# A change to a kernel

A Trainium2 kernel in Tile for eight cores. Each change is traced through the code before it is run; then its result is given, and at the end why.

## The inputs

From the reference program:

~~~python
D_MODEL = 1024
BATCH = 1
SEQ = 256
DEPTH = 1
N_MEM = 256
EPS = 1e-6
GLA_HEADS = 4
GLA_DK = D_MODEL // 16
GLA_DV = D_MODEL // 8
GLA_RANK = 16
GLA_GATE_NORMALIZER = 16.0
GLA_CHUNK = 64
MOBA_HEADS = 4
MOBA_DH = D_MODEL // 16
MOBA_BLOCK = 256
MOBA_TOPK = 3
MOBA_QBLOCK = 128
MEM_HEADS = 4
MEM_DH = D_MODEL // 16
GLA_QK_W = GLA_HEADS * GLA_DK
GLA_V_W = GLA_HEADS * GLA_DV
MOBA_W = MOBA_HEADS * MOBA_DH
MEM_W = MEM_HEADS * MEM_DH
D_MIX = GLA_V_W + MOBA_W + MEM_W
IN_SPLITS = (GLA_QK_W, GLA_QK_W, GLA_V_W, GLA_V_W, GLA_RANK, MOBA_W, MOBA_W, MOBA_W, MEM_W)
D_IN = sum(IN_SPLITS)
N_GROUPS = 4
EXPERTS_PER_GROUP = 8
N_EXPERTS = N_GROUPS * EXPERTS_PER_GROUP
MOE_TOPK = 2
MOE_FF = D_MODEL // 2
MOE_BLOCK = 128
kernel_name = 'hymba_gla_moba_mem_hmoe_layer'
_drawn_inputs = setup_float32
def setup_float32(seed: int = 0) -> dict:
    key = jax.random.key(0)
    ks = jax.random.split(key, 24)
    L = DEPTH
    def nrm(k, shape, fan_in):
        return jax.random.normal(k, shape, jnp.float32) * fan_in ** -0.5
    def gain(k, shape):
        return 1.0 + 0.02 * jax.random.normal(k, shape, jnp.float32)
    return {
        'x': jax.random.normal(ks[0], (BATCH, SEQ, D_MODEL), jnp.float32),
        'mem': jax.random.normal(ks[1], (BATCH, N_MEM, D_MODEL), jnp.float32),
        'attn_norm_g': gain(ks[2], (L, D_MODEL)),
        'mem_norm_g': gain(ks[3], (L, D_MODEL)),
        'w_in': nrm(ks[4], (L, D_MODEL, D_IN), D_MODEL),
        'w_gla_gk': nrm(ks[5], (L, GLA_RANK, GLA_QK_W), GLA_RANK),
        'b_gla_gk': 0.1 * jax.random.normal(ks[6], (L, GLA_QK_W), jnp.float32),
        'gla_out_norm_g': gain(ks[7], (L, GLA_DV)),
        'moba_q_norm_g': gain(ks[8], (L, MOBA_DH)),
        'moba_k_norm_g': gain(ks[9], (L, MOBA_DH)),
        'w_mem_kv': nrm(ks[10], (L, D_MODEL, 2 * MEM_W), D_MODEL),
        'mem_q_norm_g': gain(ks[11], (L, MEM_DH)),
        'mem_k_norm_g': gain(ks[12], (L, MEM_DH)),
        'w_out': nrm(ks[13], (L, D_MIX, D_MODEL), D_MIX),
        'ffn_norm_g': gain(ks[14], (L, D_MODEL)),
        'w_router_group': nrm(ks[15], (L, D_MODEL, N_GROUPS), D_MODEL),
        'b_router_group': 0.01 * jax.random.normal(ks[16], (L, N_GROUPS), jnp.float32),
        'w_router_expert': nrm(ks[17], (L, N_GROUPS, D_MODEL, EXPERTS_PER_GROUP), D_MODEL),
        'b_router_expert': 0.01 * jax.random.normal(ks[18], (L, N_GROUPS, EXPERTS_PER_GROUP), jnp.float32),
        'w_gate': nrm(ks[19], (L, N_EXPERTS, D_MODEL, MOE_FF), D_MODEL),
        'w_up': nrm(ks[20], (L, N_EXPERTS, D_MODEL, MOE_FF), D_MODEL),
        'w_down': nrm(ks[21], (L, N_EXPERTS, MOE_FF, D_MODEL), MOE_FF),
    }
def setup_float32(seed=0):
    import zlib
    import numpy as np
    out = dict(_drawn_inputs(seed))
    spreads = {}
    factors = {'mem_norm_g': 8.0,
     'gla_out_norm_g': 25.131,
     'moba_q_norm_g': 29.929,
     'moba_k_norm_g': 29.432,
     'mem_q_norm_g': 8.0,
     'mem_k_norm_g': 8.0,
     'b_router_group': 62.178,
     'b_router_expert': 25.006,
     'b_gla_gk': 2.903,
     'ffn_norm_g': 8.0}
    for name, (base, spread) in spreads.items():
        noise = np.random.default_rng([zlib.crc32(name.encode()), seed]).standard_normal(out[name].shape)
        drawn = base * np.exp(spread * noise) if base else spread * noise
        out[name] = jnp.asarray(drawn.astype(out[name].dtype))
    for name, factor in factors.items():
        out[name] = (out[name] * factor).astype(out[name].dtype)
    return out
def setup_inputs():
    return {k: jnp.asarray(v).astype(jnp.bfloat16) for k, v in setup_float32(0).items()}
~~~

## The kernel

This version passes the check below. Parts that the changes do not touch are left out, as marked.

~~~python
import numpy as np
import concourse.bass as bass
from concourse import mybir
F32 = mybir.dt.float32
BF = mybir.dt.bfloat16
U8 = mybir.dt.uint8
ALU = mybir.AluOpType
ACT = mybir.ActivationFunctionType
AX = mybir.AxisListType
EPS = 1e-6
NEG = -1.0e30
G8 = [list(range(8))]
def input_shard_spec():
    ax = ("core_a", "core_b", "hbm")
    return {
        "w_gate": (None, ax),
        "w_up": (None, ax),
        "w_down": (None, ax),
    }
def kernel(tc, ins, outs):
    nc = tc.nc
    V, S, P, T = nc.vector, nc.scalar, nc.gpsimd, nc.tensor
# ... lines 23 to 25 left out
    NS = mybir.DependencyInfo(mybir.DependencyClass.NoSync, mybir.DependencyReason.DATA)
    SY = mybir.DependencyInfo(mybir.DependencyClass.Sync, mybir.DependencyReason.DATA)
    def behind(later, earlier):
        tc.add_manual_dep(later.ins, earlier.ins.name, NS, reason="order")
    with tc.sbuf_pool(name="sb", bufs=1) as sb, tc.psum_pool(name="pp", bufs=8) as pp:
        def ps(shape, dt=F32, name="ps"):
            return pp.tile(shape, dt, name=name, tag="bank")
        cur = [sb]
        def st(shape, dt, name):
            return cur[0].tile(shape, dt, name=name, tag=name)
        def flat(a):
            return a.rearrange("p a b -> p (a b)")
        x_sb = st([128, 2, 1024], BF, "x_sb")
        gst = st([16, 128], BF, "gst")
        S.dma_start(out=x_sb[:, 0], in_=ins["x"][0, 0:128])
        nc.sync.dma_start(out=x_sb[:, 1], in_=ins["x"][0, 128:256])
        S.dma_start(out=gst[0:8], in_=ins["attn_norm_g"][0].rearrange("(k p) -> k p", k=8))
        S.dma_start(out=gst[8:16], in_=ins["mem_norm_g"][0].rearrange("(k p) -> k p", k=8))
        pid = nc.partition_id()
        S.preload_act_table_set("natural_log_exp_and_others")
        dum = st([128, 512], BF, "dum")
# ... lines 47 to 51 left out
        ident = st([128, 128], F32, "ident")
        P.memset(ident[:], 0.0)
        P.affine_select(out=ident[:], in_=ident[:], pattern=[[-1, 128]], compare_op=ALU.not_equal, fill=1.0, base=0, channel_multiplier=1)
        identb = st([128, 128], BF, "identb")
# ... lines 56 to 59 left out
        P.affine_select(out=trib[:], in_=onesb[:], pattern=[[1, 128]], compare_op=ALU.is_gt, fill=0.0, base=0, channel_multiplier=-1)
        iot = st([128, 32], F32, "iot")
        P.iota(iot[:], pattern=[[1, 32]], base=1000, channel_multiplier=0, allow_small_or_imprecise_dtypes=True)
        bmask = st([128, 4], F32, "bmask")
        P.memset(bmask[:], 1.0)
        P.affine_select(out=bmask[:], in_=bmask[:], pattern=[[-32, 4]], compare_op=ALU.is_ge, fill=0.0, base=0, channel_multiplier=1)
        P.affine_select(out=bmask[:], in_=bmask[:], pattern=[[32, 4]], compare_op=ALU.is_ge, fill=0.0, base=31, channel_multiplier=-1)
        dps = ps([128, 512], F32, "dps")
        def warm(n):
            return [T.matmul(dps[:], lhsT=dum[:, 0:128], rhs=dum[:], start=True, stop=True) for _ in range(n)]
        warm(11)
        gtp = ps([128, 16], BF, "gtp")
        T.transpose(gtp[:], gst[:], identb[0:16, 0:16])
        gT = st([128, 16], F32, "gT")
        V.tensor_copy(gT[:], gtp[:])
        xsh = st([128, 2, 2, 64], BF, "xsh")
        xs8 = st([128, 2, 128], BF, "xs8")
        for t in range(2):
            V.tensor_copy(xsh[:, t], x_sb[:, t].rearrange("p (b r j) -> p b r j", b=2, r=8)[:, :, bass.ds(pid, 1), :].rearrange("p b o j -> p b (o j)"))
            V.tensor_copy(xs8[:, t], x_sb[:, t].rearrange("p (d k) -> p d k", k=8)[:, :, bass.ds(pid, 1)].rearrange("p d o -> p (d o)"))
        x8p = ps([128, 256], BF, "x8p")
        for t in range(2):
            T.transpose(x8p[:, 128 * t:128 * t + 128], xs8[:, t], identb[:])
        x8T = st([128, 256], BF, "x8T")
        V.tensor_copy(x8T[:], x8p[:])
        def rsqrt(o, v, scale, name):
            ln = st(list(v.shape), F32, name + "_ln")
            S.activation(ln[:], v, ACT.Ln, bias=epst[0:v.shape[0], 0:1], scale=scale)
            S.activation(o, ln[:], ACT.Exp, scale=-0.5)
        junk = st([128, 1024], BF, "junk")
        junk2 = st([128, 1024], BF, "junk2")
        def stats(src, name):
            ss = st([128, 2], F32, name + "ss")
            S.activation(junk[:], src[:, 0], ACT.Square, accum_out=ss[:, 0:1])
            V.scalar_tensor_tensor(junk2[:], src[:, 1], 1.0, src[:, 1], ALU.mult, ALU.mult, accum_out=ss[:, 1:2])
            return ss
        def diag(ss, name):
            rs = st([128, 2], F32, name + "rs")
            rsqrt(rs[:], ss[:], 1.0 / 1024, name)
            dh = [st([128, 128], BF, name + "dh%d" % t) for t in range(2)]
            dl = [st([128, 128], BF, name + "dl%d" % t) for t in range(2)]
            for t in range(2):
                V.tensor_scalar(dh[t][:], identb[:], rs[:, t:t + 1], None, ALU.mult)
            for t in range(2):
                V.scalar_tensor_tensor(dl[t][:], ident[:], rs[:, t:t + 1], dh[t][:], ALU.mult, ALU.subtract)
            return dh, dl
        class NT:
            def __init__(self, src, dd, goff, name):
                self.src, self.dd, self.goff = src, dd, goff
                self.hi = [st([128, 256], BF, name + "h%d" % k) for k in range(8)]
                self.lo = [st([128, 256], BF, name + "l%d" % k) for k in range(8)]
            def part(self, b):
                tp = ps([128, 2, 256], F32, "tp")
                for kk in range(2):
                    k = 2 * b + kk
                    for t in range(2):
                        for i in range(2):
                            T.matmul(tp[:, kk, 128 * t:128 * t + 128], lhsT=self.src[:, t, 128 * k:128 * k + 128], rhs=self.dd[i][t][:], start=i == 0, stop=i == 1)
                for kk in range(2):
                    k = 2 * b + kk
                    g = gT[:, self.goff + k:self.goff + k + 1]
                    S.activation(self.hi[k][:], tp[:, kk], ACT.Copy, scale=g)
                    V.scalar_tensor_tensor(self.lo[k][:], tp[:, kk], g, self.hi[k][:], ALU.mult, ALU.subtract)
        msg1 = st([128, 8, 256], BF, "msg1")
        msgl = st([128, 2, 36], F32, "msgl")
        brb = st([128, 36], BF, "brb")
        gh_b = st([128, 2, 64], BF, "gh_b")
        def w_in(c0, n):
            return ins["w_in"][0, :, bass.ds(c0, n)].rearrange("(k p) c -> p k c", p=128)
        def proj_T(pt, W, nt, k):
            for i, a in enumerate((nt.hi, nt.lo)):
                T.matmul(pt, lhsT=W[:, k], rhs=a[k][:], start=(k == 0 and i == 0), stop=(k == 7 and i == 1))
        def proj_tok(pt, W, nt, t):
            for k in range(8):
                for i, a in enumerate((nt.hi, nt.lo)):
                    T.matmul(pt, lhsT=a[k][:, 128 * t:128 * t + 128], rhs=W[:, k], start=(k == 0 and i == 0), stop=(k == 7 and i == 1))
        class Router:
            def load(self):
                self.wrg = st([128, 8, 4], BF, "wrg")
                self.wre = st([128, 4, 64], BF, "wre")
                self.gf = st([128, 8], BF, "gf")
                nc.sync.dma_start(out=self.wrg[:], in_=ins["w_router_group"][0].rearrange("(p k) g -> p k g", k=8))
                nc.sync.dma_start(out=self.wre[:], in_=ins["w_router_expert"][0].rearrange("g (p k) e -> p g (k e)", k=8))
                nc.sync.dma_start(out=self.gf[:], in_=ins["ffn_norm_g"][0].rearrange("(p k) -> p k", k=8))
            def prep(self):
                self.wrh = st([128, 8, 36], BF, "wrh")
                self.wrl = st([128, 8, 36], BF, "wrl")
                wf = st([128, 8, 36], F32, "wf")
                gf = st([128, 8], F32, "gff")
                P.tensor_copy(gf[:], self.gf[:])
                P.tensor_tensor(wf[:, :, 0:4], self.wrg[:], gf[:].unsqueeze(2).to_broadcast([128, 8, 4]), ALU.mult)
                for g in range(4):
                    P.tensor_tensor(wf[:, :, 4 + 8 * g:12 + 8 * g], self.wre[:, g].rearrange("p (k e) -> p k e", k=8), gf[:].unsqueeze(2).to_broadcast([128, 8, 8]), ALU.mult)
                P.tensor_copy(self.wrh[:], wf[:])
                P.tensor_tensor(self.wrl[:], wf[:], self.wrh[:], ALU.subtract)
                self.own = [st([128, 36], BF, "wown%d" % i) for i in range(2)]
                for i, w in enumerate((self.wrh, self.wrl)):
                    P.tensor_copy(self.own[i][:], w[:, bass.ds(pid, 1), :].rearrange("p o c -> p (o c)"))
            def fold(self, wor, evac):
                wtp = ps([128, 8, 128], BF, "wtp")
                wv8 = wor[:].rearrange("p (d k) -> p d k", k=8)
                for k in range(8):
                    T.transpose(wtp[:, k], wv8[:, :, k], identb[:])
                self.wt = st([128, 8, 128], BF, "wt")
                evac(self.wt[:], wtp[:])
            def combine(self):
                wcp = ps([128, 36], F32, "wcp")
                for k in range(8):
                    for i, w in enumerate((self.wrh, self.wrl)):
                        T.matmul(wcp[:], lhsT=self.wt[:, k], rhs=w[:, k], start=(k == 0 and i == 0), stop=(k == 7 and i == 1))
                self.wc = st([128, 36], F32, "wc")
                V.tensor_copy(self.wc[:], wcp[:])
            def logits(self, mx):
                lgp = ps([128, 2, 36], F32, "lgp")
                for t in range(2):
                    tt = slice(128 * t, 128 * t + 128)
                    for i in range(2):
                        T.matmul(lgp[:, t], lhsT=x8T[:, tt], rhs=self.own[i][:], start=i == 0, stop=False)
                    T.matmul(lgp[:, t], lhsT=mx[:, tt], rhs=self.wc[:], start=False, stop=True)
                V.tensor_copy(msgl[:], lgp[:])
        def out_proj(mb, wor):
            m5 = msg1[:].rearrange("p r (t b j) -> p r t b j", t=2, b=2)
            for t in range(2):
                for b in range(2):
                    po = ps([128, 512], F32, "po")
                    T.matmul(po[:], lhsT=mb[:, 128 * t:128 * t + 128], rhs=wor[:, 512 * b:512 * b + 512], start=True, stop=True)
                    (V.tensor_copy if b else S.copy)(m5[:, :, t, b], po[:].rearrange("p (r j) -> p r j", r=8))
        with tc.If(pid < 4) as cmp, tc.sbuf_pool(name="arm_a", bufs=1) as cur[0]:
            h = pid % 4
            wqk = st([128, 8, 128], BF, "wqk")
            wv = st([128, 8, 128], BF, "wv")
            wrr = st([128, 8, 128], BF, "wrr")
            wor = st([128, 1024], BF, "wor")
            wgk_b = st([16, 128], BF, "wgk_b")
            bgk_b = st([128, 1], BF, "bgk_b")
            gob = st([128, 1], BF, "gob")
            rt = Router()
            nc.sync.dma_start(out=wlr[:, :, 0:16], in_=ins["w_in"][0, :, 1536:1552].rearrange("(k p) c -> p k c", p=128))
            nc.sync.dma_start(out=wqk[:, :, 0:64], in_=w_in(h * 64, 64))
            nc.sync.dma_start(out=wqk[:, :, 64:128], in_=w_in(h * 64 + 256, 64))
            nc.sync.dma_start(out=wv[:], in_=w_in(h * 128 + 512, 128))
            nc.sync.dma_start(out=wor[:], in_=ins["w_out"][0, bass.ds(h * 128, 128)])
            nc.sync.dma_start(out=wrr[:], in_=w_in(h * 128 + 1024, 128))
            for i in range(2):
                S.dma_start(out=wgk_b[:, 64 * i:64 * i + 64], in_=ins["w_gla_gk"][0, :, bass.ds(h * 64, 64)])
            rt.load()
            for i in range(2):
                nc.sync.dma_start(out=bgk_b[64 * i:64 * i + 64], in_=ins["b_gla_gk"][0, bass.ds(h * 64, 64)].unsqueeze(1))
            nc.sync.dma_start(out=gob[:], in_=ins["gla_out_norm_g"][0].unsqueeze(1))
            sgn = st([128, 1], F32, "sgn")
            lnq = st([128, 1], F32, "lnq")
# ... lines 211 to 216 left out
            maskf = st([128, 128], F32, "maskf")
            P.affine_select(out=maskf[:], in_=onesf[:, 0:128], pattern=[[1, 128]], compare_op=ALU.is_ge, fill=0.0, base=0, channel_multiplier=-1)
            mask = st([128, 2, 128], U8, "mask")
            for t in range(2):
                P.tensor_copy(mask[:, t], maskf[:])
            am = st([128, 2, 128], F32, "am")
            P.memset(am[:], 0.0)
            rep = st([16, 4, 32], BF, "rep")
            P.tensor_copy(rep[:], identb[0:16, 0:32].unsqueeze(1).to_broadcast([16, 4, 32]))
            bgk = st([128, 1], F32, "bgk")
            gobf = st([128, 1], F32, "gobf")
            P.tensor_copy(bgk[:], bgk_b[:])
            P.tensor_copy(gobf[:], gob[:])
            rt.prep()
            nt = NT(x_sb, diag(stats(x_sb, "x"), "x"), 0, "x")
            for b in range(4):
                nt.part(b)
            gkp = ps([128, 128], F32, "gkp")
            T.matmul(gkp[:], lhsT=rep[:].rearrange("p a b -> p (a b)"), rhs=wgk_b[:], start=True, stop=True)
            wgk = st([128, 128], F32, "wgk")
            V.tensor_copy(wgk[:], gkp[:])
            lrp = ps([128, 256], F32, "lrp")
            qkp = ps([128, 256], F32, "qkp")
            def lr(k0):
                for i, a in enumerate((nt.hi, nt.lo)):
                    for g in range(4):
                        T.matmul(lrp[32 * g:32 * g + 32], lhsT=wlr[:, k0 + g], rhs=a[k0 + g][:], start=(k0 == 0 and i == 0), stop=(k0 == 4 and i == 1), tile_position=(0, 32 * g))
            for k in range(4):
                proj_T(qkp[:], wqk, nt, k)
            lr(0)
            for k in range(4, 7):
                proj_T(qkp[:], wqk, nt, k)
            lr(4)
            proj_T(qkp[:], wqk, nt, 7)
            lrT = st([128, 256], F32, "lrT")
            V.tensor_copy(lrT[:], lrp[:])
            vp = ps([128, 2, 128], F32, "vp")
            proj_tok(vp[:, 0], wv, nt, 0)
            zp = ps([128, 256], F32, "zp")
            T.matmul(zp[:], lhsT=wgk[:], rhs=lrT[:], start=True, stop=True)
            za = st([128, 256], F32, "za")
            zm = st([128, 256], F32, "zm")
            S.activation(za[:], zp[:], ACT.Abs, bias=bgk[:, 0:1])
            V.tensor_scalar(zm[:], zp[:], bgk[:, 0:1], 0.0, ALU.add, ALU.min)
            ze = st([128, 256], F32, "ze")
# ... lines 262 to 296 left out
            sp = ps([64, 128], F32, "sp")
            T.matmul(sp[:], lhsT=kt[:], rhs=v[:, 0], start=True, stop=True)
            sst = st([64, 128], F32, "sst")
            S.activation(sst[:], sp[:], ACT.Copy, scale=fx[:, 0:1])
            op = ps([128, 256], F32, "op")
            T.matmul(op[:, 0:128], lhsT=v[:, 0], rhs=am[:, 0], start=True, stop=True)
            T.matmul(op[:, 128:256], lhsT=v[:, 1], rhs=am[:, 1], start=True, stop=False)
            T.matmul(op[:, 128:256], lhsT=sst[:], rhs=qd[:, 1], start=False, stop=True)
            V.scalar_tensor_tensor(sg[:], rp[:], gobf[:, 0:1], sg[:], ALU.mult, ALU.mult)
            rt.fold(wor, S.copy)
            rt.combine()
            sqo = st([128, 256], F32, "sqo")
            S.activation(sqo[:], op[:], ACT.Square)
            osp = ps([128, 256], F32, "osp")
            T.matmul(osp[:], lhsT=onesf[:, 0:128], rhs=sqo[:], start=True, stop=True)
            osg = st([128, 256], F32, "osg")
            V.tensor_tensor(osg[:], op[:], sg[:], ALU.mult)
            ors = st([128, 256], F32, "ors")
            rsqrt(ors[:], osp[:], 1.0 / 128, "ors")
            mx = st([128, 256], F32, "mx")
            mb = st([128, 256], BF, "mb")
            V.tensor_tensor(mb[:], osg[:], ors[:], ALU.mult)
            P.tensor_tensor(mx[:], osg[:], ors[:], ALU.mult)
            out_proj(mb, wor)
            rt.logits(mx)
        with cmp.Else(), tc.sbuf_pool(name="arm_b", bufs=1) as cur[0]:
            h = pid % 4
            mem_sb = st([128, 2, 1024], BF, "mem_sb")
            wq2 = st([128, 8, 128], BF, "wq2")
            wkk = st([128, 8, 64], BF, "wkk")
            wvv = st([128, 8, 64], BF, "wvv")
            wmk = st([128, 8, 64], BF, "wmk")
            wmv = st([128, 8, 64], BF, "wmv")
            wor = st([128, 1024], BF, "wor")
            rt = Router()
            for t in range(2):
                nc.sync.dma_start(out=mem_sb[:, t], in_=ins["mem"][0, 128 * t:128 * t + 128])
            for o, c0 in ((wq2[:, :, 0:64], 1552), (wq2[:, :, 64:128], 2320), (wkk[:], 1808)):
                nc.sync.dma_start(out=o, in_=w_in(h * 64 + c0, 64))
            for i, o in enumerate((wmk, wmv)):
                nc.sync.dma_start(out=o[:], in_=ins["w_mem_kv"][0, :, bass.ds(h * 64 + 256 * i, 64)].rearrange("(k p) c -> p k c", p=128))
            nc.sync.dma_start(out=wvv[:], in_=w_in(h * 64 + 2064, 64))
            for i in range(2):
                nc.sync.dma_start(out=wor[64 * i:64 * i + 64], in_=ins["w_out"][0, bass.ds(h * 64 + 512 + 256 * i, 64)])
            rt.load()
            gq4 = st([128, 2], BF, "gq4")
            for j, pair in enumerate((("moba_q_norm_g", "mem_q_norm_g"), ("moba_k_norm_g", "mem_k_norm_g"))):
                for i, n in enumerate(pair):
                    nc.sync.dma_start(out=gq4[64 * i:64 * i + 64, j:j + 1], in_=ins[n][0].unsqueeze(1))
            slope = st([128, 1], F32, "slope")
            nc.sync.dma_start(out=slope[:], in_=slope_tab[bass.ds(h, 1)].rearrange("a p c -> p (a c)"))
            gqf = st([128, 2], F32, "gqf")
            gqk = st([128, 1], F32, "gqk")
            P.tensor_copy(gqf[:], gq4[:])
            P.tensor_tensor(gqk[:], gqf[:, 0:1], gqf[:, 1:2], ALU.mult)
            P.tensor_scalar(gqk[:], gqk[:], 0.125, None, ALU.mult)
            dist = st([128, 256], F32, "dist")
            P.iota(dist[:], pattern=[[-1, 256]], base=128, channel_multiplier=1, allow_small_or_imprecise_dtypes=True)
            bias = st([128, 384], F32, "bias")
            P.tensor_scalar(dist[:], dist[:], slope[:, 0:1], -1.0, ALU.mult, ALU.mult)
            P.affine_select(out=bias[:, 128:384], in_=dist[:], pattern=[[-1, 256]], compare_op=ALU.is_ge, fill=NEG, base=128, channel_multiplier=1)
            P.tensor_copy(bias[:, 0:128], bias[:, 256:384])
            bd = st([128, 128], F32, "bd")
            P.memset(bd[:], 0.0)
            P.memset(bd[0:64, 0:64], 1.0)
            P.memset(bd[64:128, 64:128], 1.0)
            rt.prep()
            def norm_of(src, p0, p1, name):
                sq = st([128, 256], F32, name + "_sq")
                rn = sq
                S.activation(sq[p0:p1], src, ACT.Square)
                sp = ps([128, 256], F32, name + "_sp")
                T.matmul(sp[p0:p1], lhsT=bd[p0:p1, p0:p1], rhs=sq[p0:p1], start=True, stop=True)
                S.activation(rn[p0:p1], sp[p0:p1], ACT.Ln, bias=epst[p0:p1, 0:1], scale=1.0 / 64)
                S.activation(rn[p0:p1], rn[p0:p1], ACT.Exp, scale=-0.5)
                return rn
            qT = st([128, 256], F32, "qT")
            kT = st([128, 256], F32, "kT")
            mkT = st([128, 256], F32, "mkT")
            nt = NT(x_sb, diag(stats(x_sb, "x"), "x"), 0, "x")
            mss = stats(mem_sb, "m")
            for b in range(4):
                nt.part(b)
            q2 = ps([128, 256], F32, "q2")
            k2 = ps([128, 256], F32, "k2")
            for k in range(8):
                proj_T(q2[:], wq2, nt, k)
            nm = NT(mem_sb, diag(mss, "m"), 8, "m")
            for b in range(4):
                nm.part(b)
            for k in range(8):
                proj_T(k2[0:64], wkk, nt, k)
            rq = norm_of(q2[:], 0, 128, "q")
            V.scalar_tensor_tensor(qT[:], q2[:], gqk[:, 0:1], rq[:], ALU.mult, ALU.mult)
            rk = norm_of(k2[0:64], 0, 64, "k")
            V.tensor_tensor(kT[0:64], k2[0:64], rk[0:64], ALU.mult)
            mk = ps([128, 256], F32, "mk")
            for k in range(8):
                proj_T(mk[64:128], wmk, nm, k)
            s1 = ps([128, 384], F32, "s1")
            T.matmul(s1[:, 0:128], lhsT=qT[0:64, 0:128], rhs=kT[0:64, 0:128], start=True, stop=True)
            T.matmul(s1[:, 128:384], lhsT=qT[0:64, 128:256], rhs=kT[0:64, 0:256], start=True, stop=True)
            rmk = norm_of(mk[64:128], 64, 128, "mk")
            V.tensor_tensor(mkT[64:128], mk[64:128], rmk[64:128], ALU.mult)
            vp = ps([128, 2, 2, 64], F32, "vp")
            for t in range(2):
                proj_tok(vp[:, 0, t], wvv, nt, t)
            for t in range(2):
                proj_tok(vp[:, 1, t], wmv, nm, t)
            s2 = ps([128, 2, 256], F32, "s2")
            for t in range(2):
                T.matmul(s2[:, t], lhsT=qT[64:128, 128 * t:128 * t + 128], rhs=mkT[64:128, 0:256], start=True, stop=True)
            vs = st([128, 2, 2, 64], F32, "vs")
            S.copy(vs[:], vp[:])
            sm = st([128, 384], F32, "sm")
            V.tensor_tensor(sm[:], s1[:], bias[:], ALU.add)
            segs = [(sm[:, 0:128], 128), (sm[:, 128:384], 256), (s2[:, 0], 256), (s2[:, 1], 256)]
            prs = []
            for i, (src, n) in enumerate(segs):
                nm_ = st([128, 1], F32, "nm%d" % i)
                den = st([128, 1], F32, "den%d" % i)
                pr = st([128, n], F32, "pr%d" % i)
                V.tensor_reduce(nm_[:], src, AX.X, ALU.max, negate=True)
                S.activation(pr[:], src, ACT.Exp, bias=nm_[:, 0:1], accum_out=den[:])
                V.reciprocal(den[:], den[:])
# ... lines 422 to 433 left out
            for i in range(2):
                for j in range(2):
                    T.transpose(pts[1][:, 256 * i + 128 * j:256 * i + 128 * j + 128], prs[2 + i][:, 128 * j:128 * j + 128], ident[:])
            S.copy(pTs[1][:, 0:256], pts[1][:, 0:256])
            V.tensor_copy(pTs[1][:, 256:512], pts[1][:, 256:512])
            T.matmul(oT[0:64, 0:128], lhsT=vs[:, 0, 0], rhs=pTs[0][:, 0:128], start=True, stop=True)
            for j in range(2):
                T.matmul(oT[0:64, 128:256], lhsT=vs[:, 0, j], rhs=pTs[0][:, 128 + 128 * j:256 + 128 * j], start=j == 0, stop=j == 1)
            S.copy(mb[0:64], oT[0:64])
            V.tensor_copy(mx[0:64], oT[0:64])
            rt.fold(wor, V.tensor_copy)
            rt.combine()
            for j in range(2):
                T.matmul(oT2[64:128], lhsT=vs[:, 1, j], rhs=pTs[1][:].rearrange("p (i j q) -> p i j q", i=2, j=2)[:, :, j], start=j == 0, stop=j == 1)
            S.copy(mb[64:128], oT2[64:128])
            V.tensor_copy(mx[64:128], oT2[64:128])
            out_proj(mb, wor)
            rt.logits(mx)
        cur[0] = sb
        chain = [cmp.cond_inst]
        def after(d):
            tc.add_manual_dep(d.ins, chain[0].name, NS, reason="order")
            chain[0] = d.ins
            return d
        wg = st([128, 4, 8, 512], BF, "wg")
        wu = st([128, 4, 8, 512], BF, "wu")
        wd = st([128, 4, 4, 1024], BF, "wd")
        bulk = []
        def load(o, i):
            d = after(nc.sync.dma_start(out=o, in_=i))
            if len(bulk) >= 3:
                tc.add_manual_dep(d.ins, bulk[-3].ins.name, SY, reason="throttle")
            bulk.append(d)
        def load_gu(e):
            for b in range(2):
                for w, n in ((wg, "w_gate"), (wu, "w_up")):
                    load(w[64 * b:64 * b + 64, e], ins[n][0, e].rearrange("(b r j) f -> b j r f", b=2, r=8)[b])
        load_gu(0)
        for b in range(2):
            after(nc.sync.dma_start(out=gh_b[:, b], in_=ins["ffn_norm_g"][0].rearrange("(b r j) -> b r j", b=2, r=8)[b, bass.ds(pid, 1)].rearrange("o j -> (o j)").partition_broadcast(128)))
        after(nc.sync.dma_start(out=brb[:, 0:4], in_=ins["b_router_group"][0].partition_broadcast(128)))
        after(nc.sync.dma_start(out=brb[:, 4:36], in_=ins["b_router_expert"][0].rearrange("g e -> (g e)").partition_broadcast(128)))
        for e in range(1, 4):
            load_gu(e)
        for hh in range(2):
            for e in range(4):
                load(wd[:, e, :, 512 * hh:512 * hh + 512], ins["w_down"][0, e, :, 512 * hh:512 * hh + 512].rearrange("(k p) f -> p k f", p=128))
        all1 = st([128, 8, 256], BF, "all1")
        with tc.collective(replica_groups=G8, shared_outs=[all1[:]], sems=1, stream="a") as cc:
            (recv,) = cc.sems
# ... lines 484 to 513 left out
        L = st([128, 2, 36], F32, "L")
        for t in range(2):
            V.scalar_tensor_tensor(L[:, t], red[:, t], rs2[:, t:t + 1], brb[:], ALU.mult, ALU.add)
        def bc(a, n):
            return a.unsqueeze(2).to_broadcast([128, 2, n])
        mg = st([128, 2], F32, "mg")
# ... lines 520 to 643 left out
~~~

## The check

Each version is built for the chip and then run in the instruction-level simulator with its race detector on. The run must end, and the outputs must be finite and agree with the reference within bounds. A version can fail by a data race, a semaphore race, a deadlock, NaN or inf, wrong values, a read of memory that it has not written, or a refusal by the build. The simulator fills memory that was never written with NaN and refuses most reads of bytes that still belong to an earlier tile. Tile gives a tile its slot at its first write; tiles of one tag take their slots in the order in which the code first writes them, while other ready work may be reordered; a deadlock over slots is found when the kernel is built. The race detector takes semaphore waits and drains, with what follows from them, as order. Queue order serves between TensorE's matmuls and transposes, except in the row-tile case below; on another engine it does not order a compute instruction's write after an earlier compute instruction's read, whatever the distance. It also counts as data races, when nothing orders them, two engines on one PSUM bank and 32-partition quadrant, reads included; two matmuls from different row tiles of one tiling mode into one bank and quadrant; and two Pool instructions in which different Q7 cores both read or both write the same 16 partitions, the cores being counted from each operand's start partition. A wait on an engine's compute instruction covers its earlier compute instructions. Most reads of SBUF or PSUM bytes last written under another tensor's name are refused, padding included.

## Change 1, to the kernel above

~~~diff
--- before.py
+++ after.py
@@ -36,11 +36,10 @@
         def flat(a):
             return a.rearrange("p a b -> p (a b)")
         x_sb = st([128, 2, 1024], BF, "x_sb")
-        gst = st([16, 128], BF, "gst")
+        gst = st([8, 128], BF, "gst")
         S.dma_start(out=x_sb[:, 0], in_=ins["x"][0, 0:128])
         nc.sync.dma_start(out=x_sb[:, 1], in_=ins["x"][0, 128:256])
         S.dma_start(out=gst[0:8], in_=ins["attn_norm_g"][0].rearrange("(k p) -> k p", k=8))
-        S.dma_start(out=gst[8:16], in_=ins["mem_norm_g"][0].rearrange("(k p) -> k p", k=8))
         pid = nc.partition_id()
         S.preload_act_table_set("natural_log_exp_and_others")
         dum = st([128, 512], BF, "dum")
@@ -67,21 +66,13 @@
         dps = ps([128, 512], F32, "dps")
         def warm(n):
             return [T.matmul(dps[:], lhsT=dum[:, 0:128], rhs=dum[:], start=True, stop=True) for _ in range(n)]
-        warm(11)
-        gtp = ps([128, 16], BF, "gtp")
-        T.transpose(gtp[:], gst[:], identb[0:16, 0:16])
-        gT = st([128, 16], F32, "gT")
-        V.tensor_copy(gT[:], gtp[:])
-        xsh = st([128, 2, 2, 64], BF, "xsh")
-        xs8 = st([128, 2, 128], BF, "xs8")
-        for t in range(2):
-            V.tensor_copy(xsh[:, t], x_sb[:, t].rearrange("p (b r j) -> p b r j", b=2, r=8)[:, :, bass.ds(pid, 1), :].rearrange("p b o j -> p b (o j)"))
-            V.tensor_copy(xs8[:, t], x_sb[:, t].rearrange("p (d k) -> p d k", k=8)[:, :, bass.ds(pid, 1)].rearrange("p d o -> p (d o)"))
-        x8p = ps([128, 256], BF, "x8p")
-        for t in range(2):
-            T.transpose(x8p[:, 128 * t:128 * t + 128], xs8[:, t], identb[:])
-        x8T = st([128, 256], BF, "x8T")
-        V.tensor_copy(x8T[:], x8p[:])
+        warm(8)
+        def gains(src, name):
+            gp_ = ps([128, 8], BF, "gtp")
+            T.transpose(gp_[:], src[:], identb[0:8, 0:8])
+            g = st([128, 8], F32, name)
+            V.tensor_copy(g[:], gp_[:])
+            return g
         def rsqrt(o, v, scale, name):
             ln = st(list(v.shape), F32, name + "_ln")
             S.activation(ln[:], v, ACT.Ln, bias=epst[0:v.shape[0], 0:1], scale=scale)
@@ -104,8 +95,8 @@
                 V.scalar_tensor_tensor(dl[t][:], ident[:], rs[:, t:t + 1], dh[t][:], ALU.mult, ALU.subtract)
             return dh, dl
         class NT:
-            def __init__(self, src, dd, goff, name):
-                self.src, self.dd, self.goff = src, dd, goff
+            def __init__(self, src, dd, gT, name):
+                self.src, self.dd, self.gT = src, dd, gT
                 self.hi = [st([128, 256], BF, name + "h%d" % k) for k in range(8)]
                 self.lo = [st([128, 256], BF, name + "l%d" % k) for k in range(8)]
             def part(self, b):
@@ -117,9 +108,23 @@
                             T.matmul(tp[:, kk, 128 * t:128 * t + 128], lhsT=self.src[:, t, 128 * k:128 * k + 128], rhs=self.dd[i][t][:], start=i == 0, stop=i == 1)
                 for kk in range(2):
                     k = 2 * b + kk
-                    g = gT[:, self.goff + k:self.goff + k + 1]
+                    g = self.gT[:, k:k + 1]
                     S.activation(self.hi[k][:], tp[:, kk], ACT.Copy, scale=g)
                     V.scalar_tensor_tensor(self.lo[k][:], tp[:, kk], g, self.hi[k][:], ALU.mult, ALU.subtract)
+        def x_slices():
+            for t in range(2):
+                V.tensor_copy(xsh[:, t], x_sb[:, t].rearrange("p (b r j) -> p b r j", b=2, r=8)[:, :, bass.ds(pid, 1), :].rearrange("p b o j -> p b (o j)"))
+                V.tensor_copy(xs8[:, t], x_sb[:, t].rearrange("p (d k) -> p d k", k=8)[:, :, bass.ds(pid, 1)].rearrange("p d o -> p (d o)"))
+            x8p = ps([128, 256], BF, "x8p")
+            for t in range(2):
+                T.transpose(x8p[:, 128 * t:128 * t + 128], xs8[:, t], identb[:])
+            S.copy(x8T[:], x8p[:])
+        xsh = st([128, 2, 2, 64], BF, "xsh")
+        xs8 = st([128, 2, 128], BF, "xs8")
+        x8T = st([128, 256], BF, "x8T")
+        ssx = stats(x_sb, "x")
+        gx = gains(gst, "gx")
+        ddx = diag(ssx, "x")
         msg1 = st([128, 8, 256], BF, "msg1")
         msgl = st([128, 2, 36], F32, "msgl")
         brb = st([128, 36], BF, "brb")
@@ -184,27 +189,53 @@
                     po = ps([128, 512], F32, "po")
                     T.matmul(po[:], lhsT=mb[:, 128 * t:128 * t + 128], rhs=wor[:, 512 * b:512 * b + 512], start=True, stop=True)
                     (V.tensor_copy if b else S.copy)(m5[:, :, t, b], po[:].rearrange("p (r j) -> p r j", r=8))
+        chain = [None]
+        def after(d):
+            if chain[0] is not None:
+                tc.add_manual_dep(d.ins, chain[0].name, NS, reason="order")
+            chain[0] = d.ins
+            return d
+        wg = st([128, 4, 8, 512], BF, "wg")
+        wu = st([128, 4, 8, 512], BF, "wu")
+        wd = st([128, 4, 4, 1024], BF, "wd")
+        bulk = []
+        def load(o, i):
+            d = after(nc.sync.dma_start(out=o, in_=i))
+            if len(bulk) >= 3:
+                tc.add_manual_dep(d.ins, bulk[-3].ins.name, SY, reason="throttle")
+            bulk.append(d)
+        pieces = []
+        for e in range(4):
+            for b in range(2):
+                for w, n in ((wg, "w_gate"), (wu, "w_up")):
+                    pieces.append((w[64 * b:64 * b + 64, e], ins[n][0, e].rearrange("(b r j) f -> b j r f", b=2, r=8)[b]))
+        for hh in range(2):
+            for e in range(4):
+                cs = slice(512 * hh, 512 * hh + 512)
+                pieces.append((wd[:, e, :, cs], ins["w_down"][0, e, :, cs].rearrange("(k p) f -> p k f", p=128)))
+        def early_bulk():
+            for o, i in pieces[:3]:
+                nc.sync.dma_start(out=o, in_=i)
         with tc.If(pid < 4) as cmp, tc.sbuf_pool(name="arm_a", bufs=1) as cur[0]:
             h = pid % 4
             wqk = st([128, 8, 128], BF, "wqk")
             wv = st([128, 8, 128], BF, "wv")
             wrr = st([128, 8, 128], BF, "wrr")
             wor = st([128, 1024], BF, "wor")
-            wgk_b = st([16, 128], BF, "wgk_b")
-            bgk_b = st([128, 1], BF, "bgk_b")
+            wgk_b = st([16, 64], BF, "wgk_b")
+            bgk_b = st([64, 1], BF, "bgk_b")
             gob = st([128, 1], BF, "gob")
             rt = Router()
             nc.sync.dma_start(out=wlr[:, :, 0:16], in_=ins["w_in"][0, :, 1536:1552].rearrange("(k p) c -> p k c", p=128))
             nc.sync.dma_start(out=wqk[:, :, 0:64], in_=w_in(h * 64, 64))
             nc.sync.dma_start(out=wqk[:, :, 64:128], in_=w_in(h * 64 + 256, 64))
+            nc.sync.dma_start(out=wgk_b[:], in_=ins["w_gla_gk"][0, :, bass.ds(h * 64, 64)])
             nc.sync.dma_start(out=wv[:], in_=w_in(h * 128 + 512, 128))
+            nc.sync.dma_start(out=bgk_b[:], in_=ins["b_gla_gk"][0, bass.ds(h * 64, 64)].unsqueeze(1))
             nc.sync.dma_start(out=wor[:], in_=ins["w_out"][0, bass.ds(h * 128, 128)])
             nc.sync.dma_start(out=wrr[:], in_=w_in(h * 128 + 1024, 128))
-            for i in range(2):
-                S.dma_start(out=wgk_b[:, 64 * i:64 * i + 64], in_=ins["w_gla_gk"][0, :, bass.ds(h * 64, 64)])
+            early_bulk()
             rt.load()
-            for i in range(2):
-                nc.sync.dma_start(out=bgk_b[64 * i:64 * i + 64], in_=ins["b_gla_gk"][0, bass.ds(h * 64, 64)].unsqueeze(1))
             nc.sync.dma_start(out=gob[:], in_=ins["gla_out_norm_g"][0].unsqueeze(1))
             sgn = st([128, 1], F32, "sgn")
             lnq = st([128, 1], F32, "lnq")
@@ -223,18 +254,22 @@
             P.memset(am[:], 0.0)
             rep = st([16, 4, 32], BF, "rep")
             P.tensor_copy(rep[:], identb[0:16, 0:32].unsqueeze(1).to_broadcast([16, 4, 32]))
+            rep2 = st([64, 2, 64], BF, "rep2")
+            P.tensor_copy(rep2[:], identb[0:64, 0:64].unsqueeze(1).to_broadcast([64, 2, 64]))
             bgk = st([128, 1], F32, "bgk")
             gobf = st([128, 1], F32, "gobf")
-            P.tensor_copy(bgk[:], bgk_b[:])
+            rt.prep()
             P.tensor_copy(gobf[:], gob[:])
-            rt.prep()
-            nt = NT(x_sb, diag(stats(x_sb, "x"), "x"), 0, "x")
+            nt = NT(x_sb, ddx, gx, "x")
             for b in range(4):
                 nt.part(b)
-            gkp = ps([128, 128], F32, "gkp")
-            T.matmul(gkp[:], lhsT=rep[:].rearrange("p a b -> p (a b)"), rhs=wgk_b[:], start=True, stop=True)
+            x_slices()
+            gkp = ps([128, 3, 64], F32, "gkp")
+            T.matmul(gkp[:, 0:2], lhsT=rep[:].rearrange("p a b -> p (a b)"), rhs=wgk_b[:].unsqueeze(1).to_broadcast([16, 2, 64]), start=True, stop=True)
+            T.matmul(gkp[:, 2, 0:1], lhsT=rep2[:].rearrange("p a b -> p (a b)"), rhs=bgk_b[:], start=True, stop=True)
             wgk = st([128, 128], F32, "wgk")
-            V.tensor_copy(wgk[:], gkp[:])
+            V.tensor_copy(wgk[:], gkp[:, 0:2].rearrange("p a b -> p (a b)"))
+            V.tensor_copy(bgk[:], gkp[:, 2, 0:1])
             lrp = ps([128, 256], F32, "lrp")
             qkp = ps([128, 256], F32, "qkp")
             def lr(k0):
@@ -248,6 +283,7 @@
                 proj_T(qkp[:], wqk, nt, k)
             lr(4)
             proj_T(qkp[:], wqk, nt, 7)
+            rt.fold(wor, S.copy)
             lrT = st([128, 256], F32, "lrT")
             V.tensor_copy(lrT[:], lrp[:])
             vp = ps([128, 2, 128], F32, "vp")
@@ -303,7 +339,6 @@
             T.matmul(op[:, 128:256], lhsT=v[:, 1], rhs=am[:, 1], start=True, stop=False)
             T.matmul(op[:, 128:256], lhsT=sst[:], rhs=qd[:, 1], start=False, stop=True)
             V.scalar_tensor_tensor(sg[:], rp[:], gobf[:, 0:1], sg[:], ALU.mult, ALU.mult)
-            rt.fold(wor, S.copy)
             rt.combine()
             sqo = st([128, 256], F32, "sqo")
             S.activation(sqo[:], op[:], ACT.Square)
@@ -322,39 +357,40 @@
         with cmp.Else(), tc.sbuf_pool(name="arm_b", bufs=1) as cur[0]:
             h = pid % 4
             mem_sb = st([128, 2, 1024], BF, "mem_sb")
+            gsm = st([8, 128], BF, "gsm")
             wq2 = st([128, 8, 128], BF, "wq2")
-            wkk = st([128, 8, 64], BF, "wkk")
-            wvv = st([128, 8, 64], BF, "wvv")
-            wmk = st([128, 8, 64], BF, "wmk")
-            wmv = st([128, 8, 64], BF, "wmv")
+            wkv = st([128, 8, 128], BF, "wkv")
+            wmm = st([128, 8, 128], BF, "wmm")
             wor = st([128, 1024], BF, "wor")
             rt = Router()
             for t in range(2):
                 nc.sync.dma_start(out=mem_sb[:, t], in_=ins["mem"][0, 128 * t:128 * t + 128])
-            for o, c0 in ((wq2[:, :, 0:64], 1552), (wq2[:, :, 64:128], 2320), (wkk[:], 1808)):
+            nc.sync.dma_start(out=gsm[:], in_=ins["mem_norm_g"][0].rearrange("(k p) -> k p", k=8))
+            for o, c0 in ((wq2[:, :, 0:64], 1552), (wq2[:, :, 64:128], 2320), (wkv[:, :, 0:64], 1808), (wkv[:, :, 64:128], 2064)):
                 nc.sync.dma_start(out=o, in_=w_in(h * 64 + c0, 64))
-            for i, o in enumerate((wmk, wmv)):
-                nc.sync.dma_start(out=o[:], in_=ins["w_mem_kv"][0, :, bass.ds(h * 64 + 256 * i, 64)].rearrange("(k p) c -> p k c", p=128))
-            nc.sync.dma_start(out=wvv[:], in_=w_in(h * 64 + 2064, 64))
+            for i in range(2):
+                nc.sync.dma_start(out=wmm[:, :, 64 - 64 * i:128 - 64 * i], in_=ins["w_mem_kv"][0, :, bass.ds(h * 64 + 256 * i, 64)].rearrange("(k p) c -> p k c", p=128))
             for i in range(2):
                 nc.sync.dma_start(out=wor[64 * i:64 * i + 64], in_=ins["w_out"][0, bass.ds(h * 64 + 512 + 256 * i, 64)])
-            rt.load()
+            early_bulk()
             gq4 = st([128, 2], BF, "gq4")
             for j, pair in enumerate((("moba_q_norm_g", "mem_q_norm_g"), ("moba_k_norm_g", "mem_k_norm_g"))):
                 for i, n in enumerate(pair):
                     nc.sync.dma_start(out=gq4[64 * i:64 * i + 64, j:j + 1], in_=ins[n][0].unsqueeze(1))
             slope = st([128, 1], F32, "slope")
             nc.sync.dma_start(out=slope[:], in_=slope_tab[bass.ds(h, 1)].rearrange("a p c -> p (a c)"))
+            rt.load()
             gqf = st([128, 2], F32, "gqf")
             gqk = st([128, 1], F32, "gqk")
             P.tensor_copy(gqf[:], gq4[:])
             P.tensor_tensor(gqk[:], gqf[:, 0:1], gqf[:, 1:2], ALU.mult)
             P.tensor_scalar(gqk[:], gqk[:], 0.125, None, ALU.mult)
-            dist = st([128, 256], F32, "dist")
-            P.iota(dist[:], pattern=[[-1, 256]], base=128, channel_multiplier=1, allow_small_or_imprecise_dtypes=True)
+            sm = st([128, 384], F32, "sm")
+            dist = sm[:, 0:256]
+            P.iota(dist, pattern=[[-1, 256]], base=128, channel_multiplier=1, allow_small_or_imprecise_dtypes=True)
             bias = st([128, 384], F32, "bias")
-            P.tensor_scalar(dist[:], dist[:], slope[:, 0:1], -1.0, ALU.mult, ALU.mult)
-            P.affine_select(out=bias[:, 128:384], in_=dist[:], pattern=[[-1, 256]], compare_op=ALU.is_ge, fill=NEG, base=128, channel_multiplier=1)
+            P.tensor_scalar(dist, dist, slope[:, 0:1], -1.0, ALU.mult, ALU.mult)
+            P.affine_select(out=bias[:, 128:384], in_=dist, pattern=[[-1, 256]], compare_op=ALU.is_ge, fill=NEG, base=128, channel_multiplier=1)
             P.tensor_copy(bias[:, 0:128], bias[:, 256:384])
             bd = st([128, 128], F32, "bd")
             P.memset(bd[:], 0.0)
@@ -373,42 +409,47 @@
             qT = st([128, 256], F32, "qT")
             kT = st([128, 256], F32, "kT")
             mkT = st([128, 256], F32, "mkT")
-            nt = NT(x_sb, diag(stats(x_sb, "x"), "x"), 0, "x")
             mss = stats(mem_sb, "m")
+            nt = NT(x_sb, ddx, gx, "x")
             for b in range(4):
                 nt.part(b)
+            gm_ = gains(gsm, "gm_")
+            nm = NT(mem_sb, diag(mss, "m"), gm_, "m")
             q2 = ps([128, 256], F32, "q2")
-            k2 = ps([128, 256], F32, "k2")
+            kv = ps([128, 256], F32, "kv")
+            mkv = ps([128, 256], F32, "mkv")
             for k in range(8):
                 proj_T(q2[:], wq2, nt, k)
-            nm = NT(mem_sb, diag(mss, "m"), 8, "m")
             for b in range(4):
                 nm.part(b)
+            x_slices()
             for k in range(8):
-                proj_T(k2[0:64], wkk, nt, k)
+                proj_T(kv[:], wkv, nt, k)
             rq = norm_of(q2[:], 0, 128, "q")
             V.scalar_tensor_tensor(qT[:], q2[:], gqk[:, 0:1], rq[:], ALU.mult, ALU.mult)
-            rk = norm_of(k2[0:64], 0, 64, "k")
-            V.tensor_tensor(kT[0:64], k2[0:64], rk[0:64], ALU.mult)
-            mk = ps([128, 256], F32, "mk")
+            rk = norm_of(kv[0:64], 0, 64, "k")
+            V.tensor_tensor(kT[0:64], kv[0:64], rk[0:64], ALU.mult)
             for k in range(8):
-                proj_T(mk[64:128], wmk, nm, k)
+                proj_T(mkv[:], wmm, nm, k)
+            rmk = norm_of(mkv[64:128], 64, 128, "mk")
+            V.tensor_tensor(mkT[64:128], mkv[64:128], rmk[64:128], ALU.mult)
             s1 = ps([128, 384], F32, "s1")
             T.matmul(s1[:, 0:128], lhsT=qT[0:64, 0:128], rhs=kT[0:64, 0:128], start=True, stop=True)
             T.matmul(s1[:, 128:384], lhsT=qT[0:64, 128:256], rhs=kT[0:64, 0:256], start=True, stop=True)
-            rmk = norm_of(mk[64:128], 64, 128, "mk")
-            V.tensor_tensor(mkT[64:128], mk[64:128], rmk[64:128], ALU.mult)
+            s2 = ps([128, 2, 256], F32, "s2")
+            for t in range(2):
+                T.matmul(s2[:, t], lhsT=qT[64:128, 128 * t:128 * t + 128], rhs=mkT[64:128, 0:256], start=True, stop=True)
+            vT = st([128, 256], F32, "vT")
+            S.copy(vT[64:128], kv[64:128])
+            S.copy(vT[0:64], mkv[0:64])
             vp = ps([128, 2, 2, 64], F32, "vp")
             for t in range(2):
-                proj_tok(vp[:, 0, t], wvv, nt, t)
-            for t in range(2):
-                proj_tok(vp[:, 1, t], wmv, nm, t)
-            s2 = ps([128, 2, 256], F32, "s2")
-            for t in range(2):
-                T.matmul(s2[:, t], lhsT=qT[64:128, 128 * t:128 * t + 128], rhs=mkT[64:128, 0:256], start=True, stop=True)
+                T.transpose(vp[:, 0, t], vT[64:128, 128 * t:128 * t + 128], ident[64:128, 64:128])
+                T.transpose(vp[:, 1, t], vT[0:64, 128 * t:128 * t + 128], ident[0:64, 0:64])
             vs = st([128, 2, 2, 64], F32, "vs")
             S.copy(vs[:], vp[:])
-            sm = st([128, 384], F32, "sm")
+            rt.fold(wor, S.copy)
+            rt.combine()
             V.tensor_tensor(sm[:], s1[:], bias[:], ALU.add)
             segs = [(sm[:, 0:128], 128), (sm[:, 128:384], 256), (s2[:, 0], 256), (s2[:, 1], 256)]
             prs = []
@@ -441,8 +482,6 @@
                 T.matmul(oT[0:64, 128:256], lhsT=vs[:, 0, j], rhs=pTs[0][:, 128 + 128 * j:256 + 128 * j], start=j == 0, stop=j == 1)
             S.copy(mb[0:64], oT[0:64])
             V.tensor_copy(mx[0:64], oT[0:64])
-            rt.fold(wor, V.tensor_copy)
-            rt.combine()
             for j in range(2):
                 T.matmul(oT2[64:128], lhsT=vs[:, 1, j], rhs=pTs[1][:].rearrange("p (i j q) -> p i j q", i=2, j=2)[:, :, j], start=j == 0, stop=j == 1)
             S.copy(mb[64:128], oT2[64:128])
@@ -450,34 +489,15 @@
             out_proj(mb, wor)
             rt.logits(mx)
         cur[0] = sb
-        chain = [cmp.cond_inst]
-        def after(d):
-            tc.add_manual_dep(d.ins, chain[0].name, NS, reason="order")
-            chain[0] = d.ins
-            return d
-        wg = st([128, 4, 8, 512], BF, "wg")
-        wu = st([128, 4, 8, 512], BF, "wu")
-        wd = st([128, 4, 4, 1024], BF, "wd")
-        bulk = []
-        def load(o, i):
-            d = after(nc.sync.dma_start(out=o, in_=i))
-            if len(bulk) >= 3:
-                tc.add_manual_dep(d.ins, bulk[-3].ins.name, SY, reason="throttle")
-            bulk.append(d)
-        def load_gu(e):
-            for b in range(2):
-                for w, n in ((wg, "w_gate"), (wu, "w_up")):
-                    load(w[64 * b:64 * b + 64, e], ins[n][0, e].rearrange("(b r j) f -> b j r f", b=2, r=8)[b])
-        load_gu(0)
+        chain[0] = cmp.cond_inst
+        for o, i in pieces[3:6]:
+            load(o, i)
         for b in range(2):
             after(nc.sync.dma_start(out=gh_b[:, b], in_=ins["ffn_norm_g"][0].rearrange("(b r j) -> b r j", b=2, r=8)[b, bass.ds(pid, 1)].rearrange("o j -> (o j)").partition_broadcast(128)))
         after(nc.sync.dma_start(out=brb[:, 0:4], in_=ins["b_router_group"][0].partition_broadcast(128)))
         after(nc.sync.dma_start(out=brb[:, 4:36], in_=ins["b_router_expert"][0].rearrange("g e -> (g e)").partition_broadcast(128)))
-        for e in range(1, 4):
-            load_gu(e)
-        for hh in range(2):
-            for e in range(4):
-                load(wd[:, e, :, 512 * hh:512 * hh + 512], ins["w_down"][0, e, :, 512 * hh:512 * hh + 512].rearrange("(k p) f -> p k f", p=128))
+        for o, i in pieces[6:]:
+            load(o, i)
         all1 = st([128, 8, 256], BF, "all1")
         with tc.collective(replica_groups=G8, shared_outs=[all1[:]], sems=1, stream="a") as cc:
             (recv,) = cc.sems
~~~

### Trace

**1. Hunks in order.**
- `gst` becomes [8,128]; the `mem_norm_g` load leaves it.
- `warm(11)` becomes `warm(8)`. `gains` replaces `gtp`/`gT`, with one "bank" tile per call.
- `NT` takes a gain tile in place of an offset.
- `x_slices`, `ssx`, `gx` and `ddx` are set up before the arms. `x8T` is now evacuated by `S.copy`.
- `wg`, `wu`, `wd`, `pieces` and `early_bulk` move ahead of the `If`.
- Arm A: `wgk_b` [16,64], `bgk_b` [64,1], new `rep2`, `gkp` [128,3,64], earlier `fold`.
- Arm B: `gsm`, `wkv`, `wmm`; `dist` lies inside `sm`; new PSUM `kv`, `mkv`; `vT` and four transposes into `vp`; earlier `fold`/`combine`.
- Tail: `pieces[3:6]`, the small loads, then `pieces[6:]`.

**2. Gains.** `T.transpose(gp_[:], src[:], identb[0:8, 0:8])` takes [8,128] to [128,8] in bf16. The row of 8 elements is even and contiguous, so each pair fills an aligned word. `gst[0:8]` is fully written by its DMA. `gsm[:]` is fully written by the `mem_norm_g` DMA before `gains(gsm, "gm_")`. `self.gT[:, k:k + 1]` for k = 0, 3, 7 stays inside 8 columns. Right values.

**3. Stats and diag before the arms.** `diag(ssx, "x")` reads `epst`, whose definition is left out. The printed arm B uses `epst` without defining it and shares `rsqrt` with arm A, which points to a definition before the arms; the unseen line is not judged further. `ss` gets column 0 from ScalarE and column 1 from VectorE before `rsqrt` reads both.

**4. x_slices.** `xsh`, `xs8` and `x8T` are written in both arms, so each core writes them on whichever path it takes. `rt.logits` reads `x8T` at the end of the arm, after `S.copy(x8T[:], x8p[:])`. The two transposes into `x8p` both have K = 128, hence one row tile. This closes.

**5. Piece bookkeeping.** Per expert there are four pieces: wg b0, wu b0, wg b1, wu b1. That gives 16, and the two `hh` passes add 8, for 24. Early: 0, 1, 2. Then `pieces[3:6]` is wu e0 b1, wg e1 b0, wu e1 b0; `pieces[6:]` is 6 to 23. Each is loaded once on either path. `chain[0]` is None until `chain[0] = cmp.cond_inst`, and `early_bulk` never calls `after`. `bulk[-3]` is first used with three entries present. No gap and no cycle.

**6. Space.** The weights take 32 KiB each and already belonged to `sb`; some now live beside the arm pools. The total cannot be formed with lines 484 on left out. No finding.

**7. Arm A gate weights.** First matmul: lhsT `rep` [16,128], rhs `wgk_b` broadcast to [16,2,64], output 128 columns. This equals the old doubled copy. Second: lhsT `rep2` [64,128], rhs `bgk_b` [64,1], output column 128 of the same bank, `start=True`. Could that clear the first result? The Trainium skill's PSUM page says that a first matmul clears the written bits over the bank, not the data, and the first group is already complete. Both operands start at partition 0, so there are not two row positions. `rep2` is filled from `identb[0:64, 0:64]`, so row m of the result is `bgk_b[m % 64]`. `bgk` is then written by VectorE before the `za` activation reads it. Values hold.

**8. Arm A fold.** `wtp` is first written after `lrp` and before `vp`. Held around it: possibly `gkp`, `qkp`, `lrp`, `wtp`; four of eight banks. Its evacuation waits only on `wor` and the transposes, so the bank comes free.

**9. Arm B weights.** `wkv` columns 0:64 come from 1808 (k) and 64:128 from 2064 (v). For `wmm`, i = 0 writes 64:128 with memory k and i = 1 writes 0:64 with memory v. Consumers: `kv[0:64]` and `mkv[64:128]` go to the norms; `kv[64:128]` and `mkv[0:64]` go to `vT`. All agree.

**10. dist inside sm.** GpSimd writes `sm[:, 0:256]`, scales it in place, and reads it into `bias`. VectorE overwrites `sm` only in `V.tensor_tensor(sm[:], s1[:], bias[:], ALU.add)`, which needs `bias`, itself made from those reads. Ordered through data.

**11. The transposes into vp.** For t = 0:
`T.transpose(vp[:, 0, t], vT[64:128, ...], ident[64:128, 64:128])`
`T.transpose(vp[:, 1, t], vT[0:64, ...], ident[0:64, 0:64])`
The first contracts over partitions 64–127, the second over 0–63: 64-row tiles at row 64 and row 0 of one tiling mode. Outputs are [128,64] fp32, so every quadrant is written. `vp` is 2·2·64·4 = 1024 bytes per partition, one tile in one bank. The issue order is row 64, row 0, row 64, row 0.

Is there any order between neighbours beyond the queue? Their waits are on `S.copy(vT[64:128], ...)` and `S.copy(vT[0:64], ...)`. These order each read after ScalarE; neither makes the row-0 transpose wait for completion of the row-64 one. At t = 1 nothing new is waited for at all. Both sides are TensorE, and for such a pair Tile gives queue order only. The Trainium skill's PSUM page says that different row tiles may not access one bank at the same time and that software must synchronise them; its measurement has two such writes into one bank and quadrant raising a collision. The columns are disjoint, but the conflict goes by bank and quadrant. The old code used `proj_tok`, K = 128 throughout, and kept `s1` (rows 0–63) and `s2` (rows 64–127) in separate banks. This is a data race.

**12. Remaining arm B banks.** At `wcp`, at most `s1`, `s2`, `vp`, `wtp`, `wcp` are held; `kv` and `mkv` end with the `vT` copies and norms. Five of eight, so no slot cycle.

**13. Weighing.** The only fault found is step 11, present on every schedule on the arm B cores. No build refusal or slot deadlock shows in the printed lines. The forecast is a data race report on the `vp` bank.

Verdict before the run: it fails with a data race (chance of passing: 5 in 100).

### Result

The version failed with a data race.

~~~text
concourse.bass_interp.WorkerRaceCondition: Worker process crashed during simulation: 5 (exit code 1), 6 (exit code 1), 7 (exit code 1), 8 (exit code 1)
Worker 5 raised bass_rust.PsumBankConflict: PSUM bank conflict (core 4): PE WRITE(vp_840) and the earlier PE WRITE(vp_840) both use PSUM bank 2, partitions 0-31, and nothing orders them: the earlier instruction is PE instruction #256 and engine PE is only synchronized with PE instructions through #251. PSUM collision: two Tensor Engine matmuls from different row tiles (stationary operands at SBUF partitions 64 and 0, tiling mode 64x128) write the same PSUM bank quadrant (partitions 0-127 and 0-127) without ordering. The PE array runs different row tiles of one tiling mode concurrently; on trn2 [cut]
Prior Instruction I-841 :  PE Matmult out=[dt.float32@vp_840_set:[[256, 128], [1, 64]]] in=[dt.float32@ident_120_set+8256:[[128, 64], [1, 64]], dt.float32@vT_837_set+16384:[[256, 64], [1, 128]]] start_tensor_calc=True stop_tensor_calc=True is_transpose=True tile_size=(64, 128) tile_position=(64, 0)  layer=timed_kernel
Current Instruction I-842 :  PE Matmult wait:S[Activation_88]>=34 out=[dt.float32@vp_840_set+128:[[256, 128], [1, 64]]] in=[dt.float32@ident_120_set:[[128, 64], [1, 64]], dt.float32@vT_837_set:[[256, 64], [1, 128]]] start_tensor_calc=True stop_tensor_calc=True is_transpose=True tile_size=(64, 128) tile_position=(0, 0)  layer=timed_kernel
Prior Instruction Traceback:
File "kernel.py", line 447, in kernel
T.transpose(vp[:, 0, t], vT[64:128, 128 * t:128 * t + 128], ident[64:128, 64:128])
Current Instruction Traceback:
File "kernel.py", line 448, in kernel
T.tr
~~~

## Trying a fix

Step 11 already found this. The message's I-841, stationary at partition 64, and I-842, at partition 0, are the t = 0 pair in tiling mode 64x128, both writing PSUM bank 2 through `vp_840`. I-842's wait `S[Activation_88]>=34` concerns ScalarE; the report itself is cut. Each row tile needs its own bank.

~~~diff
--- before.py
+++ after.py
@@ -443,10 +443,11 @@
             S.copy(vT[64:128], kv[64:128])
             S.copy(vT[0:64], mkv[0:64])
-            vp = ps([128, 2, 2, 64], F32, "vp")
-            for t in range(2):
-                T.transpose(vp[:, 0, t], vT[64:128, 128 * t:128 * t + 128], ident[64:128, 64:128])
-                T.transpose(vp[:, 1, t], vT[0:64, 128 * t:128 * t + 128], ident[0:64, 0:64])
+            vp = [ps([128, 2, 64], F32, "vp%d" % i) for i in range(2)]
+            for t in range(2):
+                T.transpose(vp[0][:, t], vT[64:128, 128 * t:128 * t + 128], ident[64:128, 64:128])
+                T.transpose(vp[1][:, t], vT[0:64, 128 * t:128 * t + 128], ident[0:64, 0:64])
             vs = st([128, 2, 2, 64], F32, "vs")
-            S.copy(vs[:], vp[:])
+            for i in range(2):
+                S.copy(vs[:, i], vp[i][:])
             rt.fold(wor, S.copy)
             rt.combine()
~~~

Each of the two live tiles takes its own bank, and every transpose into one bank now starts at one row. `vs` keeps its layout, index 0 for `kv` and 1 for `mkv`. At `wcp` the held banks rise from at most five to at most six of eight: `s1`, `s2`, two of `vp`, `wtp`, `wcp`. The copies into `vs` need nothing later, so no slot cycle forms. The remaining risk is a second fault past this point, in left-out lines or the tail. Chance of passing: 83 in 100.

The patched version passed the check.

The run confirms the cure in the simulator; the patched version was not run on a chip. The four transposes stay, and each row position writes a bank of its own. The price is one more `vp` bank and a `vs` evacuation in two ScalarE copies instead of one. The pass shows that a slot assignment without deadlock exists, not that exactly six banks are held at `wcp`. The printed lines show no second place to mend.

## Why change 1 failed

The rule comes from the message and from the Trainium skill's PSUM page: two TensorE writes from different row tiles of one tiling mode may not use one PSUM bank and quadrant unless something other than queue order separates them. Before the change, `proj_tok` filled `vp` with K = 128 throughout, so a single row tile wrote that bank.

The hazard is real on a chip: the page reports error 1004 measured for such writes at four or more fp32 columns; here there are 64. This kernel on a chip was not run.

The trace in hindsight. The forecast before the run was right, and step 11 decided it: it had the two row positions, the one shared bank, and the waits that order the transposes only after the ScalarE copies.

Step 3 rested on the left-out definition of `epst`, and step 6 formed no total. The patched version leaves both places as they are and passes, so in the simulator they hold. So do the gain tiles (step 2), `dist` inside `sm` (step 10) and the absence of a slot deadlock (steps 8 and 12), the last with one `vp` bank more than step 12 counted. The pass does not confirm the exact bank counts of those two steps.

To carry over. When matmuls or transposes contract over fewer than 128 partitions, list each stationary operand's start partition. Where different row tiles of one tiling mode would write one PSUM bank and quadrant, even in disjoint columns, give each row tile its own PSUM tile, or let the later write wait for the earlier one to complete.
